# A change to a kernel

A Trainium2 kernel in Tile. Each change is traced through the code before it is run; then its result is given, and at the end why.

## The inputs

From the reference program:

~~~python
D_MODEL = 1024
BATCH = 1
SEQ = 512
DEPTH = 1
DEC_BATCH = 8
DEC_SEQ = 4
PAST_LEN = 512
PAGE_SIZE = 128
D_MIX = D_MODEL
H_ATT = 4
ATT_DQ = 64
ATT_KDIM = 2 * ATT_DQ
ATT_DV = D_MIX // 2 // H_ATT
H_ML = 4
ML_DH = D_MIX // 2 // H_ML
FFN_DIM = 2816
NUM_BUCKETS = 32
MAX_DISTANCE = 128
Q_BLOCK = 128
MLSTM_CHUNK = 64
EPS = 1e-6
D_IN = H_ATT * (2 * ATT_KDIM + ATT_DV) + 4 * H_ML * ML_DH + 2 * H_ML
kernel_name = 'hymba_diffattn_mlstm_macaron_step'
_drawn_inputs = setup_inputs
def setup_inputs(seed: int = 0) -> dict:
    key = jax.random.key(seed)
    ks = jax.random.split(key, 24)
    n_pages = PAST_LEN // PAGE_SIZE
    n_used = DEC_BATCH * n_pages
    n_phys = n_used + n_used // 4
    def nrm(k, shape, s):
        return jax.random.normal(k, shape, jnp.float32) * s
    x_prompt = nrm(ks[0], (BATCH, SEQ, D_MODEL), 1.0)
    x_sample = nrm(ks[1], (DEC_BATCH, DEC_SEQ, D_MODEL), 1.0)
    cache_k = nrm(ks[2], (DEPTH, n_phys, PAGE_SIZE, H_ATT, ATT_KDIM), 1.0)
    cache_v = nrm(ks[3], (DEPTH, n_phys, PAGE_SIZE, H_ATT, ATT_DV), 1.0)
    state_C = nrm(ks[4], (DEPTH, DEC_BATCH, H_ML, ML_DH, ML_DH), 0.1)
    state_n = nrm(ks[5], (DEPTH, DEC_BATCH, H_ML, ML_DH), 0.1)
    state_m = nrm(ks[6], (DEPTH, DEC_BATCH, H_ML), 1.0)
    page_table = jax.random.permutation(ks[7], n_phys)[:n_used].reshape(DEC_BATCH, n_pages).astype(jnp.int32)
    rel_bias = nrm(ks[8], (NUM_BUCKETS, H_ATT), 0.5)
    norm_gains = 1.0 + nrm(ks[9], (DEPTH, 6, D_MODEL), 0.05)
    ffn_w_gate = nrm(ks[10], (DEPTH, 2, D_MODEL, FFN_DIM), D_MODEL ** -0.5)
    ffn_w_up = nrm(ks[11], (DEPTH, 2, D_MODEL, FFN_DIM), D_MODEL ** -0.5)
    ffn_w_down = nrm(ks[12], (DEPTH, 2, FFN_DIM, D_MODEL), FFN_DIM ** -0.5)
    w_in = nrm(ks[13], (DEPTH, D_MODEL, D_IN), D_MODEL ** -0.5)
    b_i = nrm(ks[14], (DEPTH, 1, H_ML), 0.1)
    b_f = jnp.linspace(3.0, 6.0, H_ML, dtype=jnp.float32)[None, None, :] + nrm(ks[15], (DEPTH, 1, H_ML), 0.1)
    b_gates = jnp.concatenate([b_i, b_f], axis=1)
    lam_q = nrm(ks[16], (DEPTH, 2, ATT_DQ), 0.1)
    lam_k = nrm(ks[17], (DEPTH, 2, ATT_DQ), 0.1)
    attn_norm = 1.0 + nrm(ks[18], (DEPTH, ATT_DV), 0.05)
    mlstm_norm = 1.0 + nrm(ks[19], (DEPTH, ML_DH), 0.05)
    w_out = nrm(ks[20], (DEPTH, D_MIX, D_MODEL), D_MIX ** -0.5)
    return {'x_prompt': x_prompt, 'x_sample': x_sample, 'cache_k': cache_k, 'cache_v': cache_v,
            'state_C': state_C, 'state_n': state_n, 'state_m': state_m, 'page_table': page_table,
            'rel_bias': rel_bias, 'norm_gains': norm_gains, 'ffn_w_gate': ffn_w_gate, 'ffn_w_up': ffn_w_up,
            'ffn_w_down': ffn_w_down, 'w_in': w_in, 'b_gates': b_gates, 'lam_q': lam_q, 'lam_k': lam_k,
            'attn_norm': attn_norm, 'mlstm_norm': mlstm_norm, 'w_out': w_out}
def setup_inputs(seed=0):
    import zlib
    import numpy as np
    out = dict(_drawn_inputs(seed))
    spreads = {}
    factors = {'lam_q': 8.0, 'lam_k': 15.978, 'mlstm_norm': 2.971, 'attn_norm': 3.76}
    for name, (base, spread) in spreads.items():
        noise = np.random.default_rng([zlib.crc32(name.encode()), seed]).standard_normal(out[name].shape)
        drawn = base * np.exp(spread * noise) if base else spread * noise
        out[name] = __import__('jax').numpy.asarray(drawn.astype(out[name].dtype))
    for name, factor in factors.items():
        out[name] = (out[name] * factor).astype(out[name].dtype)
    return out
~~~

## The kernel

This version passes the check below. Parts that the changes do not touch are left out, as marked.

~~~python
import math
from contextlib import ExitStack
import numpy as np
import concourse.bass as bass
import concourse.tile as tile
from concourse import mybir
from concourse.bass import IndirectOffsetOnAxis
F32 = mybir.dt.float32
F32R = mybir.dt.float32r
I32 = mybir.dt.int32
AF = mybir.ActivationFunctionType
ALU = mybir.AluOpType
# ... lines 13 to 15 left out
SEQ = 512
NB = 8
NT = 4
NS = NB * NT
T = SEQ + NS
# ... lines 21 to 26 left out
H = 4
# ... lines 28 to 30 left out
KT = D // 128
# ... lines 32 to 59 left out
    def add(self, name, a):
        a = np.asarray(a, np.float32)
        self.cols[name] = (self.w, a.shape[0], a.shape[1])
        self.parts.append((self.w, a))
        self.w += a.shape[1]
# ... lines 65 to 69 left out
def _constants():
# ... lines 71 to 90 left out
    su.add("rows", np.stack([127 - P, (127 - t) * H + h], axis=1))
# ... lines 92 to 109 left out
class _Side:
# ... lines 111 to 114 left out
    def queue(self, name, width):
        self.queues[name] = []
        self.active[name] = []
        self.width[name] = width
    def add(self, name, gen):
        self.queues[name].append(gen)
    def step(self, *names):
        for name in names or self.queues:
            q, act = self.queues[name], self.active[name]
            while q and len(act) < self.width[name]:
# ... lines 125 to 128 left out
    def drain_queue(self, name):
        while self.queues[name] or self.active[name]:
            self.step()
    def drain(self):
        while any(self.queues.values()) or any(self.active.values()):
            self.step()
def _take(gen, n):
    for _ in range(n):
        next(gen)
def _run(*gens):
    while gens:
        gens = [g for g in gens if next(g, StopIteration) is not StopIteration]
class _Builder:
    def __init__(self, tc, ins, outs, ctx):
# ... lines 143 to 147 left out
        self.cb, self.cm, self.cs = _constants()
    def cols(self, half):
        return slice(0, HA) if half == 0 else slice(HA, T)
# ... lines 151 to 157 left out
    def split(self, raw, nk, c0, pool=None):
        nc = self.nc
        w = []
        for k0 in range(0, nk, WK):
# ... lines 162 to 164 left out
            nc.scalar.copy(out=wh[:, 0:n], in_=s)
            nc.vector.tensor_tensor(out=wl[:, 0:n], in0=s, in1=wh[:, 0:n].bitcast(F32), op=ALU.subtract)
# ... lines 167 to 169 left out
        return [(pool or self.wt).tile([128, WK, 128], F32R, name=name) for name in ("wh", "wl")]
    def mm3(self, ps, w, xh, xl, k0, first, last):
        nc = self.nc
        for k, (wh, wl) in enumerate(w):
# ... lines 174 to 196 left out
        ps = self.ps_tile()
        self.nc.tensor.matmul(ps[:, 0:n], lhsT=self.ones, rhs=ss, start=True, stop=True)
        self.rstd_act(ps[:, 0:n], D, out)
    def h_tiles(self, half):
        n = self.hw(half)
        return [self.h8.tile([128, KT, HA], F32R, name="h8")[:, :, 0:n] for _ in range(2)]
    def h_high(self, half, k, gi, hh, xk=None):
        xk = self.X[:, k, self.cols(half)] if xk is None else xk
        self.nc.scalar.activation(out=hh[:, k, :], in_=xk, func=AF.Copy, scale=self.gain[:, gi * KT + k:gi * KT + k + 1])
    def h_low(self, half, k, gi, hh, hl, xk=None):
        xk = self.X[:, k, self.cols(half)] if xk is None else xk
        self.nc.vector.scalar_tensor_tensor(out=hl[:, k, :], in0=xk, scalar=self.gain[:, gi * KT + k:gi * KT + k + 1],
                                            in1=hh[:, k, :].bitcast(F32), op0=ALU.mult, op1=ALU.subtract)
    def h_sums(self, hs, half):
# ... lines 211 to 213 left out
        for k in range(KT):
            sq = ss if k == 0 else self.tmp.tile([128, HA], F32, name="sq", bufs=3)[:, 0:n]
            nc.scalar.activation(out=sq, in_=self.X[:, k, self.cols(half)], func=AF.Square)
# ... lines 217 to 230 left out
    def post_evac(self, ps, m, half, gi, first, hold=False):
# ... lines 232 to 244 left out
    def bridge(self, half, r, gi, hs):
# ... lines 246 to 249 left out
        for k in range(0, KT + 2, 2):
            if k < KT:
                xk = self.X[:, k:k + 2, self.cols(half)]
# ... lines 253 to 268 left out
    def ffn_first(self, li, between=None):
        raws = [self.raw.tile([128, 8, 256], F32, name="raw") for _ in range(2)]
        for sub in range(2):
            cs = slice(sub * 128, sub * 128 + 128)
            for t, w in zip(raws, self.ffn_views(li)):
                self.nc.sync.dma_start(out=t[:, :, cs], in_=w[:, :, cs])
# ... lines 275 to 277 left out
    def ffn_weights(self, li, first=None, skip=0):
        wg, wu, _ = self.ffn_views(li)
        for mc in range(KF // 2):
            cs = slice(mc * 256, mc * 256 + 256)
            if mc == 0:
                rg, ru = first or self.ffn_first(li)
            else:
                rg, ru = self.load_raw(wg[:, :, cs], 256), self.load_raw(wu[:, :, cs], 256)
# ... lines 286 to 298 left out
    def ffn(self, li, hs, ws, gpost, finish, before=None, u=None, lead=None, done=None):
# ... lines 300 to 304 left out
        with ExitStack() as ctx:
            uh, ul, fp = u or self.u_tiles(li, ctx)
            sgs = {}
            def gate_out(pg, m, half, early=False):
                n = self.hw(half)
                sg = fp.tile([128, HA], F32, name="sg", bufs=3)[:, 0:n]
                nc.vector.tensor_tensor(out=sg, in0=pg, in1=self.rs(hs, half), op=ALU.mult)
# ... lines 312 to 320 left out
            def upper_out(pu, m, half):
# ... lines 322 to 326 left out
                nc.scalar.copy(out=uh[:, m, sl], in_=uu)
                nc.vector.tensor_tensor(out=ul[m][:, sl], in0=uu, in1=uh[:, m, sl].bitcast(F32), op=ALU.subtract)
            def gate(m, half, w):
                pg = self.acc_tile(half)
                _run(self.mmh(pg, w, hs, half))
                gate_out(pg, m, half)
# ... lines 333 to 336 left out
            w = [weight() for _ in range(3)]
            pg, pu, pn = done or (self.acc_tile(0), self.smp_tile(0), self.smp_tile(0))
            if not lead:
                first = [self.mmh(p, x, hs, 0) for p, x in zip((pg, pu, pn), w)]
# ... lines 341 to 347 left out
            for k in range(KT):
                if k == (6 if lead else 1):
                    self.rs(hs, 0)
                    gate_out(pg, 0, 0, True)
# ... lines 352 to 373 left out
            self.post_tiles(self.h8, "h8")
            groups = [(k0, min(WK, KF - k0)) for k0 in range(0, KF, WK)]
            def tiles(m):
                cs = slice(m * 128, m * 128 + 128)
                ra = self.raw.tile([128, 16, 128], F32, name="raw")
                nc.sync.dma_start(out=ra, in_=wd[:, 0:16, cs])
                rb = self.raw.tile([128, 16, 128], F32, name="raw")
                nc.sync.dma_start(out=rb[:, 0:6, :], in_=wd[:, 16:22, cs])
# ... lines 382 to 404 left out
    def next_h(self, gi, weights, take):
        hs = [None, None]
        ws = (weights, [])
        def steps():
# ... lines 409 to 412 left out
            with self.tc.issue_after(self.last_evac):
                ws[1].extend(next(weights) for _ in range(take - 1))
# ... lines 415 to 420 left out
    def memory(self):
        nc, tc, ec = self.nc, self.tc, self.ctx.enter_context
        self.per = ec(tc.tile_pool(name="per", bufs=1))
        self.h8 = ec(tc.tile_pool(name="h8", bufs=4))
        self.raw = ec(tc.tile_pool(name="raw", bufs=2))
        self.wt = ec(tc.tile_pool(name="wt", bufs=24 // WK))
# ... lines 427 to 432 left out
        self.X = per.tile([128, KT, T], F32, name="X")
# ... lines 434 to 440 left out
    def setup(self):
# ... lines 442 to 453 left out
        for kk in range(2):
            cs = slice(kk * 512, kk * 512 + 512)
            for b, (t0, n) in enumerate(BLOCKS[0]):
                nc.sync.dma_start(out=xt[0:n, b, cs], in_=xp[t0:t0 + n, cs])
        def second():
            for b, (t0, n) in enumerate(BLOCKS[1]):
                n0 = min(t0 + n, SEQ) - t0
# ... lines 461 to 471 left out
        def turn(half, k):
            c0 = half * HA
            ps = self.acc_tile(0) if half == 0 and k in (3, 4) else self.ps_tile()
            for b, (t0, n) in enumerate(BLOCKS[half]):
# ... lines 476 to 482 left out
        def copy(half, k, f):
            f(out=self.X[:, k, self.cols(half)], in_=xps.pop((half, k)))
# ... lines 485 to 487 left out
        ps = self.acc_tile(0), self.smp_tile(0), self.smp_tile(0)
# ... lines 489 to 493 left out
        jobs = {"t": turn, "h": parts, "w": split, "m": step, "s": sums,
                "a": lambda *a: copy(*a, nc.scalar.copy), "d": lambda *a: copy(*a, nc.vector.tensor_copy)}
# ... lines 496 to 504 left out
    def bias_windows(self, space):
        nc = self.nc
        o, r, w = self.cs.cols["oh"]
# ... lines 508 to 511 left out
        ps = self.ps_tile()
# ... lines 513 to 518 left out
    def mix_consts(self, mp, gk):
# ... lines 520 to 523 left out
        w = self.cs.cols["oh"][0]
# ... lines 525 to 539 left out
        def scv(name):
            o, r, w = self.cs.cols[name]
            return sc[0:r, o:o + w]
        self.mcv, self.scv = mcv, scv
        rows = gk.tile([128, 2], I32, name="rows")
        nc.vector.tensor_copy(out=rows, in_=scv("rows"))
        self.strip = mp.tile([128, H, 256], F32, name="strip")
        nc.gpsimd.indirect_dma_start(out=self.strip.rearrange("p h c -> p (h c)"), out_offset=None,
                                     in_=self.windows.rearrange("p h c -> p (h c)"),
                                     in_offset=IndirectOffsetOnAxis(ap=rows[:, 0:1], axis=0))
        self.sbias = mp.tile([128, 256], F32, name="sbias")
        nc.gpsimd.indirect_dma_start(out=self.sbias, out_offset=None, in_=self.windows.rearrange("p h c -> (p h) c"),
                                     in_offset=IndirectOffsetOnAxis(ap=rows[:, 1:2], axis=0))
# ... lines 553 to 556 left out
        nc.vector.tensor_reduce(out=le, in_=lp, axis=AX.X, op=ALU.add)
        nc.scalar.activation(out=le, in_=le, func=AF.Exp)
        yield
        ps = self.ps_tile()
# ... lines 561 to 579 left out
    def gate_weights(self):
# ... lines 581 to 585 left out
        for k0 in range(0, KT, WK):
            wh = self.wt.tile([128, WK, 128], F32R, name="wh")
            nc.gpsimd.memset(wh.bitcast(F32), 0.0)
            for a in range(2):
                s = raw[:, k0:k0 + WK, a * 4:a * 4 + 4]
                d, e = (slice(b, b + 4) for b in (a * 32, 64 + a * 32))
                nc.scalar.copy(out=wh[:, :, d], in_=s)
                nc.vector.tensor_tensor(out=wh[:, :, e], in0=s, in1=wh[:, :, d].bitcast(F32), op=ALU.subtract)
            w += [(wh[:, k, 0:36], wh[:, k, 0:100]) for k in range(WK)]
        return w
    def mm_gates(self, ps, w, hs, half):
        nc = self.nc
        hh, hl = hs[half][:2]
        for k, (high, both) in enumerate(w):
# ... lines 600 to 605 left out
    def gates(self, mp, gk, ig, lf):
# ... lines 607 to 619 left out
        nc.vector.scalar_tensor_tensor(out=lf, in0=lf, scalar=0.0, in1=e, op0=ALU.min, op1=ALU.subtract)
        b = e
        m = gk.tile([H, T], F32, name="m")
        for c in range(4):
            s = slice(c * 128, c * 128 + 128)
            nc.vector.tensor_tensor_scan(b[:, s], ones[0:H, :], lf[:, s], 0.0, ALU.mult, ALU.add)
        S = slice(SEQ, T)
        nc.vector.tensor_tensor_scan(b[:, S], self.scv("rstm"), lf[:, S], 0.0, ALU.mult, ALU.add)
        nc.vector.tensor_tensor_scan(m[:, 0:SEQ], lf[:, 0:SEQ], ig[:, 0:SEQ], 0.0, ALU.add, ALU.max)
# ... lines 629 to 638 left out
        nc.gpsimd.dma_start(out=self.o["m_prompt"].rearrange("l o h -> h (l o)"), in_=m[:, SEQ - 1:SEQ])
# ... lines 640 to 644 left out
        nc.vector.tensor_tensor(out=row_r, in0=b, in1=m, op=ALU.subtract)
# ... lines 646 to 656 left out
        nc.vector.tensor_tensor(out=ce[0:4], in0=ig, in1=b, op=ALU.subtract)
        nc.scalar.activation(out=ce[32:36], in_=m, func=AF.Exp, scale=-1.0)
        self.rw = mp.tile([36, 2, SEQ], F32R, name="rw")
        nc.gpsimd.memset(self.rw.bitcast(F32), 0.0)
        for a, row in enumerate((row_r, w)):
            nc.scalar.copy(out=self.rw[0:4, a, :], in_=row[:, 0:SEQ])
            nc.vector.tensor_tensor(out=self.rw[32:36, a, :], in0=row[:, 0:SEQ], in1=self.rw[0:4, a, :].bitcast(F32),
                                    op=ALU.subtract)
        self.sel36 = mp.tile([36, H, 128], F32R, name="sel36")
        nc.vector.tensor_copy(out=self.sel36, in_=self.scv("sel36").rearrange("p (h x) -> p h x", h=H))
        for _ in range(6):
            yield
        ps = self.ps_tile()
# ... lines 670 to 677 left out
        cs = gk.tile([NS, H], F32, name="ccols")
        nc.vector.tensor_copy(out=cs, in_=ps[0:NS, 144:144 + H])
# ... lines 680 to 683 left out
        for a, row in enumerate((row_r[:, S], w[:, S], es)):
            nc.vector.tensor_tensor(out=ex[:, a], in0=dl, in1=row.unsqueeze(1).to_broadcast([H, H, NS]), op=ALU.mult)
        yield
        ps = self.ps_tile()
# ... lines 688 to 694 left out
        nc.vector.tensor_tensor(out=ds, in0=ps[0:NS, 0:128].rearrange("p (h t) -> p h t", h=H),
                                in1=cs.unsqueeze(2).to_broadcast([NS, H, NS]), op=ALU.add)
# ... lines 697 to 702 left out
        nc.vector.tensor_reduce(out=self.wss, in_=wl_, axis=AX.X, op=ALU.add)
        nst = gk.tile([NS, 128], F32, name="nst")
        nc.gpsimd.dma_start(out=nst, in_=i["state_n"][0].rearrange("b h d -> (b h) d"))
        ps = self.ps_tile()
# ... lines 707 to 713 left out
        ps = self.acc_tile(half)
        _run(self.mmh(ps, w, hs, half))
        self.proj_out(ps, hs, dst, half, scale)
    def proj_out(self, ps, hs, dst, half, scale):
        nc = self.nc
        r = self.rs(hs, half)
        d = dst[:, self.cols(half)]
        if scale is None:
            return nc.vector.tensor_tensor(out=d, in0=ps, in1=r, op=ALU.mult)
        return nc.vector.scalar_tensor_tensor(out=d, in0=ps, scalar=scale, in1=r, op0=ALU.mult, op1=ALU.mult)
    def proj_to(self, w, hs, dst, scale):
        for half in range(2):
            self.proj_half(w, hs, dst, half, scale)
            yield
    def tok_major(self, src, dst):
        nc = self.nc
        ps = self.ps_tile()
        for b in range(4):
            nc.tensor.transpose(ps[:, b * 128:b * 128 + 128], src[:, b * 128:b * 128 + 128], self.ident)
        nc.scalar.copy(out=dst, in_=ps.rearrange("p (b d) -> p b d", b=4))
    def head_out(self, y, rows, which):
        nc = self.nc
        ps = self.ps_tile()
        nc.tensor.transpose(ps[:, 0:128], y, self.ident)
        nc.vector.tensor_scalar(out=rows, in0=ps[:, 0:128], scalar1=self.hg[:, which:which + 1], scalar2=None, op0=ALU.mult)
    def attn_head(self, h, k, v, side):
        nc = self.nc
        hd = self.hd
# ... lines 742 to 748 stand in the diff
        yield
        self.tok_major(k, kt)
        nc.gpsimd.dma_start(out=self.o["k_prompt"][0, 0].rearrange("(b p) h d -> p b h d", p=128)[:, :, h, :], in_=kt)
        nc.vector.tensor_copy(out=self.kas[:, h, :], in_=k[:, SEQ:T])
        nc.vector.tensor_copy(out=self.vas[:, h, :], in_=v[:, SEQ:T])
        self.new_keys += 1
# ... lines 755 to 771 stand in the diff
                nc.vector.tensor_tensor_reduce(L[:, 0:f], ps[:, 0:f], strip[:, 0:1].to_broadcast([128, f]), 1.0, -3.0e38,
                                               ALU.add, ALU.max, z[:, 4 + c:5 + c])
            nc.vector.tensor_tensor_reduce(L[:, f:n], ps[:, f:n], strip[:, 256 - n + f:256], 1.0,
                                           z[:, 4 + c:5 + c] if f else -3.0e38, ALU.add, ALU.max, z[:, c:c + 1])
            nc.vector.tensor_scalar_mul(z[:, c:c + 1], z[:, c:c + 1], -1.0)
            nc.scalar.activation(out=L[:, 0:n], in_=L[:, 0:n], func=AF.Exp, bias=z[:, c:c + 1],
                                 accum_out=z[:, 2 + c:3 + c])
            P.append(L)
        nc.vector.reciprocal(out=z[:, 2:4], in_=z[:, 2:4])
        nc.vector.tensor_tensor(out=z[:, 3:4], in0=z[:, 3:4], in1=self.nlam, op=ALU.mult)
        nc.vector.tensor_scalar(out=P[1][:, 0:n], in0=P[1][:, 0:n], scalar1=z[:, 3:4], scalar2=None, op0=ALU.mult)
        nc.vector.scalar_tensor_tensor(out=P[0][:, 0:n], in0=P[0][:, 0:n], scalar=z[:, 2:3], in1=P[1][:, 0:n],
                                       op0=ALU.mult, op1=ALU.add)
        yield
        yield
        ps = self.ps_tile()
        for kb in range(qb + 1):
            nc.tensor.transpose(ps[:, kb * 128:kb * 128 + 128], P[0][:, kb * 128:kb * 128 + 128], self.ident)
        aT = wk.tile([128, 512], F32, name="aT", bufs=2)
        nc.scalar.copy(out=aT[:, 0:n], in_=ps[:, 0:n])
        yield
        po = self.ps_tile()
        for kb in range(qb + 1):
            nc.tensor.matmul(po[:, 0:128], lhsT=aT[:, kb * 128:kb * 128 + 128], rhs=vt[:, kb, 0:128],
                             start=kb == 0, stop=kb == qb)
        y = wk.tile([128, 128], F32, name="y", bufs=3)
        nc.scalar.activation(out=y, in_=po[:, 0:128], func=AF.Square, accum_out=z[:, 4:5])
        self.rstd_act(z[:, 4:5], DH, z[:, 4:5])
        nc.vector.tensor_scalar(out=y, in0=po[:, 0:128], scalar1=z[:, 4:5], scalar2=None, op0=ALU.mult)
        yield
        self.head_out(y, self.X[:, h, qb * 128:qb * 128 + 128], 0)
    def attn_samples(self):
        nc = self.nc
        wk = self.wk
        caches = [self.i[n][0].rearrange("n p h d -> (n p) (h d)") for n in ("cache_k", "cache_v")]
        def page(which, b, pg):
            t = self.pg.tile([128, 512], F32, name="pgin", bufs=7)
            nc.gpsimd.indirect_dma_start(out=t[:, 0:512], out_offset=None, in_=caches[which],
                                         in_offset=IndirectOffsetOnAxis(ap=self.idx[:, b * NPG + pg:b * NPG + pg + 1], axis=0))
# ... lines 811 to 813 left out
        ahead = [page(0, 4 * g + j, pg) for g, pg, j in todo[:AHEAD]]
        dm = self.mcv("dmask")
        for g in range(2):
# ... lines 817 to 822 left out
            for p in range(NPG // 2):
                for j in range(4):
                    kT = self.pg.tile([128, H, 256], F32, name="pgT", bufs=2)
                    for e in range(2):
# ... lines 827 to 833 left out
                        nc.scalar.copy(out=kT[:, :, e * 128:e * 128 + 128], in_=ps.rearrange("p (h k) -> p h k", h=H))
# ... lines 835 to 841 left out
            if g == 0:
                while self.new_keys < H:
                    yield
                for src, dst, name in ((self.vas, vtok, "v_sample"), (self.kas, None, "k_sample")):
# ... lines 846 to 848 left out
                    if dst is None:
                        dst = self.pg.tile([128, H, 256], F32, name="pgT", bufs=2)[0:NS, :, 0:128]
                    nc.scalar.copy(out=dst, in_=ps[0:NS, :].rearrange("p (h d) -> p h d", h=H))
                    nc.gpsimd.dma_start(out=self.o[name][0].rearrange("b t h d -> (b t) h d"), in_=dst)
                    yield
            Ls = self.pg.tile([128, PAST + NS], F32, name="Ls", bufs=1)
            z = wk.tile([128, 6], F32, name="z", bufs=6)
# ... lines 856 to 870 left out
            s2 = self.pg.tile([128, 128], F32, name="s2", bufs=1)
# ... lines 872 to 874 left out
            for pg in range(NPG):
                nc.tensor.matmul(ps[:, pg * 128:pg * 128 + 128], lhsT=Ls[:, pg * 128:pg * 128 + 128], rhs=s2,
                                 start=True, stop=True)
            aT = self.pg.tile([128, 512], F32, name="saT", bufs=1)
            nc.scalar.copy(out=aT, in_=ps)
            ps2 = self.smp.tile([128, 512], F32, name="smp")
            nc.tensor.matmul(ps2[0:NS, 0:128], lhsT=Ls[:, PAST:PAST + NS], rhs=s2, start=True, stop=True)
            an = self.pg.tile([NS, 128], F32, name="san", bufs=1)
            nc.scalar.copy(out=an, in_=ps2[0:NS, 0:128])
            yield
            po = self.smp.tile([128, 512], F32, name="smp")
            for j in range(4):
                sj = slice(32 * j, 32 * j + 32)
                nc.tensor.matmul(po[sj, :], lhsT=an[:, sj], rhs=vtok, start=True, stop=False, tile_position=(0, 32 * j))
            for pg in range(NPG):
                for j in range(4):
                    sj = slice(32 * j, 32 * j + 32)
                    nc.tensor.matmul(po[sj, :], lhsT=aT[:, pg * 128 + 32 * j:pg * 128 + 32 * j + 32], rhs=vps[j],
                                     start=False, stop=pg == NPG - 1, tile_position=(0, 32 * j))
                if pg < NPG - 1:
                    vps = [page(1, 4 * g + j, pg + 1) for j in range(4)]
                yield
                yield
            y = wk.tile([128, 128], F32, name="y", bufs=3)
            nc.vector.tensor_scalar(out=y, in0=po[:, 0:128], scalar1=dm[:, 0:1], scalar2=None, op0=ALU.mult)
            for h in range(1, H):
                nc.vector.scalar_tensor_tensor(out=y, in0=po[:, h * 128:h * 128 + 128], scalar=dm[:, h:h + 1], in1=y,
                                               op0=ALU.mult, op1=ALU.add)
            y2 = wk.tile([128, 128], F32, name="y", bufs=3)
            nc.scalar.activation(out=y2, in_=y, func=AF.Square, accum_out=z[:, 4:5])
            self.rstd_act(z[:, 4:5], DH, z[:, 4:5])
            nc.vector.tensor_scalar(out=y, in0=y, scalar1=z[:, 4:5], scalar2=None, op0=ALU.mult)
            yield
            ps = self.smp.tile([128, 512], F32, name="smp")
            nc.tensor.transpose(ps[:, 0:128], y, self.ident)
            src = ps[:, 0:128].rearrange("p (j x) -> p j x", j=4)[:, :, 0:16].rearrange("p j (h t) -> p h j t", h=H)
            dst = self.X[:, 0:H, SEQ + 16 * g:SEQ + 16 * g + 16].rearrange("p h (j t) -> p h j t", j=4)
            nc.vector.tensor_scalar(out=dst, in0=src, scalar1=self.hg[:, 0:1], scalar2=None, op0=ALU.mult)
            yield
    def ml_norm(self, num, den, e, n, z):
        nc = self.nc
        nc.scalar.activation(out=z[:, 0:1], in_=den, func=AF.Abs)
        nc.vector.tensor_tensor(out=z[:, 0:1], in0=z[:, 0:1], in1=e, op=ALU.max)
        nc.vector.reciprocal(out=z[:, 0:1], in_=z[:, 0:1])
        y = self.wk.tile([128, 128], F32, name="y", bufs=3)
        nc.scalar.activation(out=y, in_=num, func=AF.Square, scale=z[:, 0:1], accum_out=z[:, 1:2])
        self.rstd_act(z[:, 1:2], DH, z[:, 1:2])
        nc.vector.tensor_scalar(out=y, in0=num, scalar1=z[:, 0:1], scalar2=z[:, 1:2], op0=ALU.mult, op1=ALU.mult)
        return y
    def ml_head(self, h, q, k, v):
        nc = self.nc
        hd, wk = self.hd, self.wk
        kt = hd.tile([128, 4, 128], F32, name="kt")
        vt = hd.tile([128, 4, 132], F32, name="vt")
# ... lines 929 to 935 stand in the diff
            nc.scalar.activation(out=E[:, c, :], in_=E[:, c, :], func=AF.Exp, bias=self.ccol[:, c, h:h + 1])
        self.tok_major(k, kt)
# ... lines 938 to 944 stand in the diff
        self.tok_major(v, vt[:, :, 0:128])
        yield
        ps = self.ps_tile()
        for c in range(4):
            s = slice(c * 128, c * 128 + 128)
            nc.tensor.matmul(ps[:, s], lhsT=k[:, s], rhs=q[:, s], start=True, stop=True)
        for c in range(4):
            nc.vector.tensor_scalar(out=kt[:, c, :], in0=kt[:, c, :], scalar1=E[:, c, 127:128], scalar2=None, op0=ALU.mult)
        pt = E
        nc.vector.tensor_tensor(out=pt, in0=ps.rearrange("p (c t) -> p c t", c=4), in1=E, op=ALU.mult)
        yield
        C = None
        last = None
        for c in range(4):
            s = slice(c * 128, c * 128 + 128)
            kv = self.ps_tile()
            nc.tensor.matmul(kv[:, 0:130], lhsT=kt[:, c, :], rhs=vt[:, c, 0:130], start=True, stop=True)
            Cn = wk.tile([128, 132], F32, name="C")
            if c == 0:
                nc.vector.tensor_copy(out=Cn[:, 0:130], in_=kv[:, 0:130])
            else:
                nc.vector.scalar_tensor_tensor(out=Cn[:, 0:130], in0=C[:, 0:130], scalar=fw[:, c:c + 1], in1=kv[:, 0:130],
                                               op0=ALU.mult, op1=ALU.add)
            num = self.ps_tile()
            nc.tensor.matmul(num[:, 0:130], lhsT=pt[:, c, :], rhs=vt[:, c, 0:130], start=True, stop=c == 0)
            if c:
                nc.tensor.matmul(num[:, 0:130], lhsT=qw[:, s], rhs=C[:, 0:130], start=False, stop=True)
            z = wk.tile([128, 6], F32, name="z", bufs=6)
            y = self.ml_norm(num[:, 0:128], num[:, 128:129], self.ecol[:, c, h:h + 1], 128, z)
            if last:
                self.head_out(*last)
            last = (y, self.X[:, 4 + h, s], 1)
            C = Cn
            yield
        self.head_out(*last)
        nc.gpsimd.dma_start(out=self.o["C_prompt"][0, 0, h], in_=C[:, 0:128])
        nc.vector.tensor_copy(out=self.nnew[:, NS + h:NS + h + 1], in_=C[:, 128:129])
        if h == H - 1:
            ps = self.ps_tile()
            nc.tensor.transpose(ps[0:H, 0:128], self.nnew[:, NS:NS + H], self.ident)
            nst = wk.tile([128, 128], F32, name="y", bufs=3)[0:H, :]
            nc.vector.tensor_copy(out=nst, in_=ps[0:H, 0:128])
            nc.gpsimd.dma_start(out=self.o["n_prompt"][0, 0], in_=nst)
    def ml_state(self):
        nc = self.nc
        sC = self.i["state_C"][0]
        for h in range(H):
            for q2 in range(2):
                C = self.pg.tile([128, 4, 132], F32, name="cs", bufs=2)
                nc.gpsimd.dma_start(out=C[:, :, 0:128], in_=sC[4 * q2:4 * q2 + 4, h].rearrange("b d e -> d b e"))
                nc.gpsimd.tensor_copy(out=C[:, :, 128:130],
                                      in_=self.ncol[:, 16 * q2:16 * q2 + 16].rearrange("p (b h) -> p b h", h=H)[:, :, h:h + 1].to_broadcast([128, 4, 2]))
                yield C
    def ml_sample_head(self, h):
        nc = self.nc
        wk = self.wk
        maskb = self.mcv("maskb")
        oC = self.o["C_sample"][0]
        ahead = [next(self.states), next(self.states)]
        ps = self.ps_tile()
        for a in range(2):
            nc.tensor.transpose(ps[0:NS, a * 128:a * 128 + 128], self.sm[:, 1 + a, h, :], self.ident)
        nc.tensor.matmul(ps[0:NS, 256:256 + NS], lhsT=self.sm[:, 1, h, :], rhs=self.sm[:, 0, h, :], start=True, stop=True)
        ks = wk.tile([NS, 128], F32, name="ks", bufs=1)
        nc.vector.tensor_scalar(out=ks, in0=ps[0:NS, 0:128], scalar1=self.wss[:, h:h + 1], scalar2=None, op0=ALU.mult)
        vs = wk.tile([NS, 132], F32, name="vs", bufs=1)
        nc.vector.memset(vs[:, 128:130], 1.0)
        nc.vector.tensor_copy(out=vs[:, 0:128], in_=ps[0:NS, 128:256])
        b0, b1, b2 = (slice(a * NS, a * NS + NS) for a in range(3))
        kr = wk.tile([3 * NS, 128], F32R, name="kr", bufs=1)
        for b in (b0, b2):
            nc.scalar.copy(out=kr[b], in_=ks)
        nc.vector.tensor_tensor(out=kr[b1], in0=ks, in1=kr[b0].bitcast(F32), op=ALU.subtract)
        vr = wk.tile([3 * NS, 128], F32R, name="vr", bufs=1)
        for b in (b0, b1):
            nc.scalar.copy(out=vr[b], in_=vs[:, 0:128])
        nc.vector.tensor_tensor(out=vr[b2], in0=vs[:, 0:128], in1=vr[b0].bitcast(F32), op=ALU.subtract)
        p = wk.tile([NS, NS], F32, name="ps")
        nc.vector.tensor_tensor(out=p, in0=ps[0:NS, 256:256 + NS], in1=self.ds[:, h, :], op=ALU.mult)
        w = self.sw[:, h, :].rearrange("p (b t) -> p b t", b=NB)
        a = self.qwm[:, 0, 0:4]
        nc.vector.tensor_tensor(out=bass.AP(tensor=a.tensor, offset=a.offset, ap=[a.ap[0], [NS + NT, NB], [1, NT]]),
                                in0=self.sm[:, 0, h, :].rearrange("p (b t) -> p b t", b=NB), in1=w, op=ALU.mult)
        yield
        ns = self.ps_tile()
        nc.tensor.matmul(ns[0:NS, 0:130], lhsT=p, rhs=vs[:, 0:130], start=True, stop=False)
        for q2 in range(2):
            C = ahead[q2]
            for bb in range(4):
                b = 4 * q2 + bb
                nc.tensor.matmul(ns[0:NS, 0:130], lhsT=self.qwm[:, b, :], rhs=C[:, bb, 0:130], start=False, stop=b == NB - 1)
        nc.scalar.copy(out=self.nsb[32 * h:32 * h + 32, 0:130], in_=ns[0:NS, 0:130])
# ... lines 1037 to 1043 stand in the diff
            kv = self.ps_tile()
            nc.tensor.matmul(kv, lhsT=kr, rhs=vb, start=True, stop=True)
            for bb in range(4):
                b = 4 * q2 + bb
                nc.vector.scalar_tensor_tensor(out=C[:, bb, 0:128], in0=C[:, bb, 0:128], scalar=w[:, b, NT - 1:NT],
                                               in1=kv[:, bb * 128:bb * 128 + 128], op0=ALU.mult, op1=ALU.add)
            nc.gpsimd.dma_start(out=oC[4 * q2:4 * q2 + 4, h].rearrange("b d e -> d b e"), in_=C[:, :, 0:128])
        ps = self.ps_tile()
        nc.tensor.matmul(ps[:, 0:NB], lhsT=ks, rhs=maskb[0:NS], start=True, stop=True)
        n3 = self.nnew[:, 0:NS].rearrange("p (b h) -> p b h", h=H)[:, :, h]
        nc.vector.tensor_tensor(out=n3, in0=self.ncol[:, 0:NS].rearrange("p (b h) -> p b h", h=H)[:, :, h], in1=w[:, :, NT - 1], op=ALU.mult)
        nc.vector.tensor_tensor(out=n3, in0=n3, in1=ps[:, 0:NB], op=ALU.add)
        yield
    def ml_sample_end(self):
        nc = self.nc
        z = self.wk.tile([128, 6], F32, name="z", bufs=6)
        y = self.ml_norm(self.nsb[:, 0:128], self.nsb[:, 128:129], self.ecs, 128, z)
        yield
        ps = self.ps_tile()
        nc.tensor.transpose(ps[:, 0:128], y, self.ident)
        nc.vector.tensor_scalar(out=self.X[:, H:2 * H, SEQ:T], in0=ps[:, 0:128].rearrange("p (h t) -> p h t", h=H),
                                scalar1=self.hg[:, 1:2], scalar2=None, op0=ALU.mult)
        nc.tensor.transpose(ps[0:NS, 128:256], self.nnew[:, 0:NS], self.ident)
        nst = self.wk.tile([128, 128], F32, name="y", bufs=3)[0:NS, :]
        nc.vector.tensor_copy(out=nst, in_=ps[0:NS, 128:256])
        nc.gpsimd.dma_start(out=self.o["n_sample"][0].rearrange("b h d -> (b h) d"), in_=nst)
    def out_gate(self, w, hs, half, og):
        nc = self.nc
        ps = self.acc_tile(half)
        _run(self.mmh(ps, w, hs, half))
        t = og[:, self.cols(half)]
        nc.vector.tensor_tensor(out=t, in0=ps, in1=self.rs(hs, half), op=ALU.mult)
        nc.scalar.activation(out=t, in_=t, func=AF.Exp, scale=-1.0)
        nc.scalar.activation(out=t, in_=t, func=AF.Ln, bias=1.0)
        nc.scalar.activation(out=t, in_=t, func=AF.Exp, scale=-1.0)
    def mix_weights(self):
        yield self.gate_weights()
        for mt in [0, 4, 8, 1, 2, 3] + [4 * a + h for h in range(1, H) for a in (1, 2)]:
            yield self.w_in_tile(mt)
        for h in range(H):
            for a in range(3):
                yield self.w_in_tile(12 + 4 * a + h)
        for h in range(H):
            yield self.w_in_tile(24 + h)
    def mix(self, hs, ws, gpost, finish, before):
        nc, tc = self.nc, self.tc
        gen, ready = ws
        def weight():
            return ready.pop(0) if ready else next(gen)
        xd = tc.dram_tile([128, KT, T], F32, name="x_keep")
        def keep(half):
            nc.gpsimd.dma_start(out=xd[:, :, self.cols(half)], in_=self.X[:, :, self.cols(half)])
        keep(0)
        side = _Side()
        side.queue("prep", 1)
        side.queue("attn", 3)
        side.queue("ml", 1)
        side.queue("mls", 1)
        side.queue("smp", 1)
        with ExitStack() as ctx:
            ec = ctx.enter_context
            mp = self.mp = ec(tc.tile_pool(name="mixp", bufs=1))
            hdp = tc.tile_pool(name="hd", bufs=2, side="right")
            self.hd = hdp.__enter__()
            gkp = tc.tile_pool(name="gk", bufs=1)
            def project(*jobs):
                for dst, scale in jobs:
                    yield from self.proj_to(weight(), hs, dst, scale)
            def tile_of(name):
                return self.hd.tile([128, T], F32, name=name)
            def run(g, steps=1, marks=()):
                for _ in g:
                    with ExitStack() as after:
                        for ins in marks:
                            after.enter_context(tc.issue_after(ins))
                        for _ in range(steps):
                            side.step()
            aq = [self.X[:, 4 + h, :] for h in range(H)]
            asc, msc = DQ ** -0.5, DH ** -0.5
            with gkp as gk:
                side.add("prep", self.mix_consts(mp, gk))
                side.step()
                ig = gk.tile([H, T], F32, name="ig")
                lf = gk.tile([H, T], F32, name="lf")
                k, v = tile_of("k"), tile_of("v")
                w = [weight() for _ in range(3)]
                def gate_rows(ps, half):
                    r, sl = self.rs(hs, half), self.cols(half)
                    low = self.tmp.tile([128, HA], F32, name="sqe")[0:36, 0:self.hw(half)]
                    nc.scalar.copy(out=low, in_=ps[64:100])
# ... lines 1134 to 1140 left out
                    else:
                        ps += [self.smp_tile(half), self.smp_tile(half)]
                    products = [f(p, x, hs, half) for f, p, x in zip((self.mm_gates, self.mmh, self.mmh), ps, w)]
                    if half:
                        _run(*products)
                    else:
                        _run(products[0])
                        next(before)
                        keep(1)
                        for g in products[1:]:
                            _run(g)
                    gate_rows(ps[0], half)
                    for p, dst, scale in ((ps[1], aq[0], asc), (ps[2], k, None)):
                        mark = self.proj_out(p, hs, dst, half, scale)
                side.add("prep", self.gates(mp, gk, ig, lf))
                side.add("prep", self.bias_new(mp))
                run(project((v, None), *((aq[h], asc) for h in range(1, 1 + NQ))), GSTEP, (self.last_mm, mark.ins))
                side.drain()
            self.wk = ec(tc.tile_pool(name="wk", bufs=2))
            self.pg = ec(tc.tile_pool(name="pg", bufs=2))
            self.qz = mp.tile([128, NB, H, 32], F32, name="qz")
            nc.gpsimd.memset(self.qz, 0.0)
            self.kas = mp.tile([128, H, NS], F32, name="kas")
            self.vas = mp.tile([128, H, NS], F32, name="vas")
            self.sm = mp.tile([128, 3, H, NS], F32, name="sm")
            self.qwm = mp.tile([128, NB, NS], F32, name="qwm")
            nc.gpsimd.memset(self.qwm, 0.0)
            self.nsb = mp.tile([128, 132], F32, name="nsb")
            self.nnew = mp.tile([128, NS + H], F32, name="nnew")
            self.states = self.ml_state()
            self.new_keys = 0
            side.add("prep", self.attn_head(0, k, v, side))
            run(project(*((aq[h], asc) for h in range(1 + NQ, H))))
            for h in range(H):
                for c in range(2):
                    nc.gpsimd.tensor_copy(
                        out=self.qz_diag(c, h),
                        in_=aq[h][c * 64:c * 64 + 64, SEQ:T].rearrange("p (g j t) -> p g j t", g=2, j=4))
            side.add("smp", self.attn_samples())
            for h in range(1, H):
                k, v = tile_of("k"), tile_of("v")
                run(project((k, None), (v, None)))
                side.add("prep", self.attn_head(h, k, v, side))
            for h in range(H):
                qkv = [tile_of(n) for n in "qkv"]
                run(project(*zip(qkv, (None, msc, None))))
                side.add("ml", self.ml_head(h, *qkv))
                for a, src in enumerate(qkv):
                    nc.vector.tensor_copy(out=self.sm[:, a, h, :], in_=src[:, SEQ:T])
                side.add("mls", self.ml_sample_head(h))
            side.add("mls", self.ml_sample_end())
            og = []
            ogs = mp.tile([128, H, NS], F32, name="ogs")
            for h in range(H):
                w = weight()
                og.append(tile_of("qkvq"[h]))
                for half in range(2):
                    self.out_gate(w, hs, half, og[h])
                    side.step()
                    for _ in range(MLX):
                        side.step("ml")
                nc.gpsimd.tensor_copy(out=ogs[:, h, :], in_=og[h][:, SEQ:T])
            for q in ("ml", "prep", "attn"):
                side.drain_queue(q)
            def gated(c0, c1):
                for h in range(H):
                    y = self.X[:, H + h, c0:c1]
                    nc.vector.tensor_tensor(out=y, in0=y, in1=og[h][:, c0:c1], op=ALU.mult)
            gated(0, HA)
            gated(HA, SEQ)
            hdp.__exit__(None, None, None)
            yp = tc.tile_pool(name="y8", bufs=2, side="right")
# ... lines 1213 to 1215 left out
            def mixed(half):
                a, b = self.h_tiles(half)
                for k in range(KT):
                    y = self.X[:, k, self.cols(half)]
                    nc.scalar.copy(out=a[:, k, :], in_=y)
                    nc.vector.tensor_tensor(out=b[:, k, :], in0=y, in1=a[:, k, :].bitcast(F32), op=ALU.subtract)
# ... lines 1222 to 1228 left out
            ws = [next(gen) for _ in range(KEPT)]
            def mat(i, m, w, half):
                if i == 3:
                    nc.scalar.dma_start(out=self.X[:, :, self.cols(half)], in_=xd[:, :, self.cols(half)])
# ... lines 1233 to 1236 left out
            for i in range(KT):
# ... lines 1238 to 1241 left out
                side.step()
            side.drain()
            y = self.X[:, H:2 * H, SEQ:T]
            nc.vector.tensor_tensor(out=y, in0=y, in1=ogs, op=ALU.mult)
            mixed(1)
        with tc.tile_pool(name="wt2", bufs=(KT - KEPT) * KT // WK) as pool:
            ws.extend(tiles(KT - KEPT, pool))
            for i, w in enumerate(ws):
# ... lines 1250 to 1258 left out
    def final(self):
# ... lines 1260 to 1262 left out
        xt = [self.h8.tile([128, 2, D], F32, name="h8") for _ in range(2)]
# ... lines 1264 to 1266 left out
        def plain(t0, n, x, kk):
            ps = self.ps_tile()
            for k in range(4):
                nc.tensor.transpose(ps[0:n, k * 128:k * 128 + 128], self.X[:, kk * 4 + k, t0:t0 + n], self.ident)
            nc.scalar.copy(out=x[:, kk * 512:kk * 512 + 512], in_=ps[0:n, :])
# ... lines 1272 to 1277 left out
        def turn(half, i, kk, ks):
            t0, n, _ = blocks[half][i]
# ... lines 1280 to 1282 left out
            for k in ks:
                nc.tensor.transpose(tps[half, i, kk][0:n, k * 128:k * 128 + 128],
                                    self.yt[half][:, kk * 4 + k, c0:c0 + n], self.ident)
        def out(half, i, kk, r, dma):
# ... lines 1287 to 1290 left out
            n0 = min(t0 + n, SEQ) - t0
            cs = slice(kk * 512, kk * 512 + 512)
            if n0 < n:
                nc.scalar.dma_start(out=ys[:, cs], in_=xv[n0:n])
            dma.dma_start(out=yp[t0:t0 + n0, cs], in_=xv[0:n0])
        def sums(half, i, ss, out, start, stop):
            t0, n, _ = blocks[half][i]
# ... lines 1298 to 1302 left out
        for k in range(0, KT, 4):
            xk = self.X[:, k:k + 4, 0:HA]
# ... lines 1305 to 1314 left out
        ps = self.acc.tile([128, 512], F32, name="acc")
        rt = self.tmp.tile([128, 3], F32, name="rt")
        for i in range(2):
            for a, ss in enumerate((self.ssp[1], self.last_sq)):
                sums(1, i, ss, ps[:, i:i + 1], a == 0, a == 1)
        self.rstd_act(ps[:, 0:2], D, rt[:, 0:2])
        for n, (kk, i) in enumerate(((kk, i) for kk in (1 - late // 4, late // 4) for i in range(2))):
# ... lines 1322 to 1341 left out
_OUTS = [('y_prompt', (1, SEQ, D)), ('y_sample', (NB, NT, D)),
         ('k_prompt', (1, 1, SEQ, H, 128)), ('v_prompt', (1, 1, SEQ, H, 128)),
# ... lines 1344 to 1346 left out
def kernel(**inputs):
# ... lines 1348 to 1357 left out
    for i, (name, shape) in enumerate(_OUTS):
# ... lines 1359 to 1364 left out
~~~

## The check

Each version is built for the chip and then run in the instruction-level simulator with its race detector on. The run must end, and the outputs must be finite and agree with the reference within bounds. A version can fail by a data race, a semaphore race, a deadlock, NaN or inf, wrong values, a read of memory that it has not written, or a refusal by the build. The simulator fills memory that was never written with NaN and refuses most reads of bytes that still belong to an earlier tile. Tile gives a tile its slot at its first write; tiles of one tag take their slots in the order in which the code first writes them, while other ready work may be reordered; a deadlock over slots is found when the kernel is built.

## Change 1, to the kernel above

~~~diff
--- before.py
+++ after.py
@@ -742,7 +742,7 @@
         kt = hd.tile([128, 4, 128], F32, name="kt")
         vt = hd.tile([128, 4, 132], F32, name="vt")
         for qb in range(4):
-            side.add("attn", self.attn_block(h, qb, self.X[:, 4 + h, :], k, vt))
+            side.add("attn", self.attn_block(h, qb, self.X[:, 4 + h, qb * 128:qb * 128 + 128], k, vt))
         self.tok_major(v, vt[:, :, 0:128])
         nc.gpsimd.dma_start(out=self.o["v_prompt"][0, 0].rearrange("(b p) h d -> p b h d", p=128)[:, :, h, :],
                             in_=vt[:, :, 0:128])
@@ -755,17 +755,37 @@
     def qz_diag(self, c, h):
         a = self.qz[c * 64:c * 64 + 64, 0, h, 4 * c:4 * c + 4]
         return bass.AP(tensor=a.tensor, offset=a.offset, ap=[a.ap[0], [4 * H * 32, 2], [H * 32 + 8, 4], [1, NT]])
+    def comp(self, c):
+        return slice(c * 64, c * 64 + 64), slice(64 - c * 64, 128 - c * 64)
     def attn_block(self, h, qb, q, k, vt):
         nc = self.nc
         wk = self.wk
         n = (qb + 1) * 128
         P = []
+        if qb == 1:
+            self.ks = ks = [self.pg.tile([128, 4, 132], F32R, name="cs", bufs=2).rearrange("p a b -> p (a b)")[:, 0:SEQ] for _ in range(2)]
+            for c, kc in enumerate(ks):
+                own, other = self.comp(c)
+                nc.scalar.copy(out=kc[own], in_=k[own, 0:SEQ])
+                nc.vector.tensor_tensor(out=kc[other], in0=k[own, 0:SEQ], in1=kc[own].bitcast(F32), op=ALU.subtract)
+        if qb:
+            ks = self.ks
+            qt = self.pg.tile([128, 4, 128], F32R, name="vb", bufs=2)
+            for c in range(2):
+                own, other = self.comp(c)
+                for rows in (own, other):
+                    nc.scalar.copy(out=qt[rows, c, :], in_=q[own])
+                nc.vector.tensor_tensor(out=qt[own, 2, :], in0=q[own], in1=qt[own, c, :].bitcast(F32), op=ALU.subtract)
         z = wk.tile([128, 6], F32, name="z", bufs=6)
         for c in range(2):
             ps = self.ps_tile()
-            nc.tensor.matmul(ps[:, 0:n], lhsT=q[c * 64:c * 64 + 64, qb * 128:qb * 128 + 128],
-                             rhs=k[c * 64:c * 64 + 64, 0:n], start=True, stop=True)
-            L = wk.tile([128, 512], F32, name="L", bufs=5)
+            own, other = self.comp(c)
+            if qb == 0:
+                nc.tensor.matmul(ps[:, 0:n], lhsT=q[own], rhs=k[own, 0:n], start=True, stop=True)
+            else:
+                nc.tensor.matmul(ps[:, 0:n], lhsT=qt[:, c, :], rhs=ks[c][:, 0:n], start=True, stop=False)
+                nc.tensor.matmul(ps[:, 0:n], lhsT=qt[own, 2, :], rhs=ks[c][own, 0:n], start=False, stop=True)
+            L = wk.tile([128, 512], F32, name="L", bufs=4)
             f = max(n - 256, 0)
             strip = self.strip[:, h, :]
             if f:
@@ -929,7 +949,7 @@
         nc.vector.memset(vt[:, :, 128:130], 1.0)
         br = self.ps_tile()
         nc.tensor.matmul(br, lhsT=self.sel36[:, h, :], rhs=self.rw[:, 0, :], start=True, stop=True)
-        E = wk.tile([128, 512], F32, name="L", bufs=5).rearrange("p (c t) -> p c t", c=4)
+        E = wk.tile([128, 512], F32, name="L", bufs=4).rearrange("p (c t) -> p c t", c=4)
         nc.vector.tensor_tensor(out=E, in0=br.rearrange("p (c t) -> p c t", c=4),
                                 in1=self.mcv("tri").unsqueeze(1).to_broadcast([128, 4, 128]), op=ALU.add)
         for c in range(4):
@@ -938,7 +958,7 @@
         yield
         bw = self.ps_tile()
         nc.tensor.matmul(bw, lhsT=self.sel36[:, h, :], rhs=self.rw[:, 1, :], start=True, stop=True)
-        qw = wk.tile([128, 512], F32, name="L", bufs=5)
+        qw = wk.tile([128, 512], F32, name="L", bufs=4)
         nc.vector.tensor_tensor(out=qw[:, 128:512], in0=q[:, 128:512], in1=bw[:, 128:512], op=ALU.mult)
         fw = wk.tile([128, 4], F32, name="fw")
         nc.vector.tensor_copy(out=fw, in_=bw.rearrange("p (c t) -> p c t", c=4)[:, :, 127])
@@ -1037,7 +1057,7 @@
         yield
         for q2 in range(2):
             C = ahead[q2]
-            vb = self.pg.tile([3 * NS, 4, 128], F32R, name="vb", bufs=1)
+            vb = self.pg.tile([128, 4, 128], F32R, name="vb", bufs=2)[0:3 * NS]
             nc.vector.tensor_tensor(out=vb, in0=vr.bitcast(F32).unsqueeze(1).to_broadcast([3 * NS, 4, 128]),
                                     in1=maskb[:, 4 * q2:4 * q2 + 4].unsqueeze(2).to_broadcast([3 * NS, 4, 128]), op=ALU.mult)
             yield
~~~

### Trace

1. Hunks in order.
 - `attn_head`: each block now gets a 128-column slice of `self.X[:, 4 + h, :]`.
 - `comp` is new and returns two 64-partition halves. `attn_block` takes two `cs` tiles (pool `pg`, bufs=2) as `self.ks` at `qb == 1`, and one `vb` tile as `qt` for every `qb >= 1`. Scores for `qb >= 1` use two F32R matmuls. `L` goes from 5 to 4 slots.
 - `ml_head`: `E` and `qw` declare `L` with bufs=4.
 - `ml_sample_head`: `vb` becomes 128 partitions with bufs=2, sliced to `[0:3 * NS]`, that is 96.

2. Slice and arithmetic. For qb=3 the old columns were 384:512 and the caller now passes the same ones, so `q[own]` is [64,128]. For c=0, own is 0:64 and other is 64:128; for c=1 they swap. `kc[own]` holds the rounded key and `kc[other]` the remainder. `qt[:, c, :]` holds the rounded query in both halves. The K=128 product gives qh·kh + qh·kl, and `qt[own, 2, :]` with `ks[c][own]` adds ql·kh. Only ql·kl is dropped. The values are right.

3. Are all bytes read also written? `kc[:, 0:512]` is filled on both halves out of 528 columns. `qt` slots 0 and 1 are filled on all partitions, and slot 2 on half 0 by c=0 and half 1 by c=1. For c=0 only the own half of slot 2 is read, written just above. Slot 3 is never read. Nothing unwritten is read.

4. Operand rules. The copy `qt[other] <- q[own]` moves between partition starts 0 and 64; the subtract has both SBUF inputs starting at `own`, hence in one quadrant, which satisfies the quadrant warning in the Trainium skill's page "VectorE: DVE Perf Modes". The accumulation is one group: `start=True, stop=False`, then `start=False, stop=True`, over the same columns of one bank. The second matmul has K=64 at start 0 or 64, and both its operands start there.

5. Does `self.ks` get overwritten too early? Blocks start in queue order, and a block's whole score part precedes its first `yield`. So (h,3) reads `self.ks` before (h+1,1) replaces it. The Python reference is the proper one.

6. Space: `vb` gains one slot of 4*128*4 = 2048 bytes and `L` loses one of 2048. The `cs` size stays 4*132*4. The sum is unchanged.

7. Who else holds `cs`? `ml_state` writes `name="cs", bufs=2`, and `ahead = [next(self.states), next(self.states)]` takes both slots in the first step of `ml_sample_head`. They stay in use through `yield`s until the last `scalar_tensor_tensor` on `C` and the store to `oC`. Question: can an attention block with `qb == 1` start between?

8. Schedule by hand. A block has four `yield`s, five steps; "attn" has width 3. A project job yields twice, one `side.step()` each. `NQ` is on a left-out line, so try each value. The body of `step` is partly left out; it is taken to advance each active generator once, in order prep, attn, ml, mls.
 - NQ=1: head 0 blocks 0,1,2 run steps 1-5 and (0,3) runs 6-10. Head 1 is added after step 8: (1,0),(1,1) run 9-13, (1,2) 11-15. Head 2 is added after 12: (1,3),(2,0) run 14-18, (2,1) 16-20. Head 3 is added after 16: (2,2),(2,3) run 19-23, (3,0) 21-25. The ml projections of head 0 take steps 17-22, so `ml_sample_head(0)` starts in step 23 and takes both `cs` slots. In step 24, (3,1) and (3,2) start, and (3,1) asks for two `cs` tiles.
 - NQ=0: (2,2),(2,3),(3,0) run 21-25; the sample head starts at 25; (3,1) at 26.
 - NQ=2: the sample head starts at 21, (3,1) at 22.
 - NQ=3: the sample head starts at 19, (3,1) at 21.
 In every case the request falls while both C tiles are held.

9. How long are the C tiles held? Trip NQ=1: step 23 runs to the `yield` after the `qwm` product, step 24 runs the `ns` products, step 25 reaches the first `vb`, and `C` is updated only after the `yield` behind it. So in step 24 none is free.

10. Could the wait be merely slow? `ks` needs C released. C's release needs `kv`, from `matmul(kv, lhsT=kr, rhs=vb)`. That `vb` is written in step 25, after the `qt` tiles of (3,1) and (3,2) in the same tag, which has two slots. Both `qt` tiles are read by `matmul(..., rhs=ks[c][:, 0:n])`, which waits on `ks`. So `vb` waits for `qt`, `qt` for `ks`, `ks` for C, and C for `vb`: a closed cycle on printed lines. For NQ=0, (3,1),(3,2),(3,3) all start in step 26 while the first `vb` comes at step 27, the same cycle. For NQ=2 the pair starts in 22 and `vb` is at 23. For NQ=3 they start in 21, where attn precedes mls, and the first `vb` is also in step 21: attn's tiles come first.

11. A second link points the same way if `ps_tile` draws on one tag (its body is left out): the sample head's later `ps` tiles, first written after the scores of (3,1), would queue behind a first write that waits on `ks`. Reordering cannot help, because first writes within a tag keep code order.

12. `L` with four slots: each block keeps `P[0]` over two `yield`s, and `E` and `qw` are kept by `ml_head`, so three blocks plus these want five. Whether this alone blocks depends on the hidden PSUM slot count and is left open.

13. Ranking: values, bytes read, operands and space came out sound. The shared `cs` slots close a cycle with `vb` for each NQ tried, independent of timing on the chip, and a slot cycle is met when the kernel is built. The forecast is a deadlock, with the hidden part of `step` as the main doubt.

Verdict before the run: it deadlocks (chance of passing: 7 in 100).

### Result

The version deadlocked.

~~~text
DeadlockException: Deadlock detected!
Tile vs_7480 (needed by I-7481, InstMemset from kernel.py::1031) is waiting for a slot of tag 'vs' (without tag= or offset=, a tile's tag is its name) of pool 'wk' (bufs=1); all of that tag's slots are held by vs_6955.
Tile h8_9035 (needed by I-9037, InstTensorCopy from kernel.py::1240) is waiting for a slot of tag 'h8' (without tag= or offset=, a tile's tag is its name) of pool 'h8' (bufs=4); all of that tag's slots are held by h8_4514, h8_4515, h8_4821, h8_4822.
Tile cs_6995 (needed by I-6997, InstTensorCopy from kernel.py::769) is waiting for a slot of tag 'cs' (without tag= or offset=, a tile's tag is its name) of pool 'pg' (bufs=2); all of that tag's slots are held by cs_6943, cs_6946.
Tile vt_7600 (needed by I-7601, InstMemset from kernel.py::949) is waiting for a slot of tag 'vt' (without tag= or offset=, a tile's tag is its name) of pool 'hd' (bufs=2); all of that tag's slots are held by vt_6453, vt_6927.
Tile vb_7148 (needed by I-7149, InstTensorTensor from kernel.py::1061) is waiting for a slot of tag 'vb' (without tag= or offset=, a tile's tag is its name) of pool 'pg' (bufs=2); all of that tag's slots are held by vb_7001, vb_7027.
Tile k_6865 (needed by I-7133, InstTensorScalarPtr from kernel.py::723) is waiting for a slot of tag 'k' (without tag= or offset=, a tile's tag is its name) of pool 'hd' (bufs=2); all of that tag's slots are held by k_6160, k_6414.
Tile wh_7849 (needed by I-7851, InstTensorCopy from kernel.py::165) is waiting for a slot of tag 'wh' (without tag= or offset=, a tile's tag is its name) of pool 'wt' (bufs=6); all of that tag's slots are held by wh_7415, wh_7419, wh_7555, wh_7559, wh_7695, wh_7699.
Tile pgin_7817 (needed by I-7820, InstDMACopy from kernel.py::829) is waiting for a slot of tag 'pgin' (without tag= or offset=, a tile's tag is its name) of pool 'pg' (bufs=7); all of that tag's slots are held by pgin_6077, pgin_6136, pgin_6146, pgin_7673, pgin_7683, pgin_7751, pgin_7761.
[cut]
~~~

## Trying a fix

Step 10 found it: cs_6943 and cs_6946 are the state tiles, cs_6995 is the key split at line 769, and vb_7001 and vb_7027 are the `qt` tiles ahead of vb_7148. A repair can trace all split-key readers before `ahead` takes `cs`; gating `ml_sample_head` adds no bytes.

~~~diff
--- before.py
+++ after.py
@@ -798,4 +798,6 @@
                                  accum_out=z[:, 2 + c:3 + c])
             P.append(L)
+        if qb == 3:
+            self.scored += 1
         nc.vector.reciprocal(out=z[:, 2:4], in_=z[:, 2:4])
         nc.vector.tensor_tensor(out=z[:, 3:4], in0=z[:, 3:4], in1=self.nlam, op=ALU.mult)
@@ -1021,4 +1023,6 @@
         maskb = self.mcv("maskb")
         oC = self.o["C_sample"][0]
+        while self.scored < H:
+            yield
         ahead = [next(self.states), next(self.states)]
         ps = self.ps_tile()
@@ -1190,4 +1194,5 @@
             self.states = self.ml_state()
             self.new_keys = 0
+            self.scored = 0
             side.add("prep", self.attn_head(0, k, v, side))
             run(project(*((aq[h], asc) for h in range(1 + NQ, H))))
~~~

The state tiles now follow the scores of block (3,3), so every `cs` and `vb` request of attention precedes them and waits on nothing of theirs. No bytes are added, and `side.drain()` still finishes the delayed heads. The open risk is `L` with four slots: by hand count `E`, three kept `P[0]` tiles and one `P[1]` can want five for a moment, which likely resolves if `ps_tile` has a slot to spare. Chance of passing: 77 in 100.

The patched version passed the check.

The run confirms that `ml_sample_head`, held back until `self.scored` reaches `H`, no longer closes the cycle, and that four `L` slots suffice in this version; the patched version was not run on a chip. The doubt about `L` rested on left-out lines. The patch cures the fault, keeps the whole change, and gives up the first sample head's overlap with head 3's later scores. No other printed place takes `cs`.

## Why change 1 failed

The deciding rule stands under "The check": a tile gets its slot at its first write, and tiles of one tag are first written in code order. A later tile therefore cannot pass an earlier one that waits, even if its own data is ready.

In the kernel before the change, `attn_block` took neither `cs` nor `vb`; only the state and sample code used them.

On a chip. The build stops while the instructions are being ordered, so no program exists and nothing reaches a chip.

The trace in hindsight. The forecast before the first run was right. Steps 7 to 10 decided it. The step counts recomputed for the four `NQ` values agree.

Part of the body of `_Side.step` and the value of `NQ` are left out, so step 8 rested on an assumed advance order. The result bears out its outcome, two `qt` tiles ahead of the sample head's `vb`. Under that order this fits `NQ` of 1 or 2 better than 0, where a third `qt` would stand before it, or 3, where `cs_6995` would come after I-7133, the `k` projection that runs before the step with the first `vb`.

Step 11 guessed at `ps_tile`, and no run tested that link alone. Step 12's doubt over four `L` slots is settled for the patched version, which keeps four and passes.

To carry over. When a change borrows an existing pool tag for a second generator, step the interleaving by hand and list, for each tag, who holds every slot and what must run to free it. Two tags shared by two generators can close a slot cycle even when the space total is unchanged, and even when the code of both asks for them in the same order: here the sample head holds `cs` and waits for `vb`, while attention, whose `qt` writes need no `cs`, holds `vb` and waits for `cs`.
